# A change to a kernel

A Trainium2 kernel in Tile. Each change is traced through the code before it is run; then its result is given, and at the end why.

## The inputs

From the reference program:

~~~python
D_MODEL = 2048
BATCH = 1
SEQ = 512
DEPTH = 2
HEAD_DIM = 128
N_HEADS_NA = 6
N_HEADS_DIL = 6
N_HEADS_MEM = 4
W_NA = N_HEADS_NA * HEAD_DIM
W_DIL = N_HEADS_DIL * HEAD_DIM
W_MEM = N_HEADS_MEM * HEAD_DIM
MIX_WIDTH = W_NA + W_DIL + W_MEM
IN_SPLITS = (W_NA,) * 4 + (W_DIL,) * 4 + (W_MEM,) * 2
IN_COLS = sum(IN_SPLITS)
N_MEM = 256
GRID_W = 64
NA_WIN_ROWS = 8
NA_WIN_COLS = 16
NA_QCOL_BLOCK = 16
NA_KCOL_BLOCK = 32
DIL_CONFIGS = ((128, 1), (512, 4), (2048, 16))
ROPE_THETA = 10000.0
EPS = 1e-6
NEG = -1e30
SCALE = HEAD_DIM ** -0.5
kernel_name = "hybrid_natten_dilated_memory_encoder"
_drawn_inputs = setup_inputs
def setup_inputs(seed: int = 0) -> dict:
    key = jax.random.key(seed)
    ks = jax.random.split(key, 10)
    f32 = jnp.float32
    x = jax.random.normal(ks[0], (BATCH, SEQ, D_MODEL), f32)
    mem = jax.random.normal(ks[1], (BATCH, N_MEM, D_MODEL), f32)
    norm_g = 1.0 + 0.02 * jax.random.normal(ks[2], (DEPTH, D_MODEL), f32)
    w_in = jax.random.normal(ks[3], (DEPTH, D_MODEL, IN_COLS), f32) * D_MODEL ** -0.5
    na_rpb = 0.02 * jax.random.normal(ks[4], (DEPTH, N_HEADS_NA, 2 * NA_WIN_ROWS - 1, 2 * NA_WIN_COLS - 1), f32)
    mem_norm_g = 1.0 + 0.02 * jax.random.normal(ks[5], (D_MODEL,), f32)
    w_mem_kv = jax.random.normal(ks[6], (DEPTH, D_MODEL, 2 * W_MEM), f32) * D_MODEL ** -0.5
    w_out = jax.random.normal(ks[7], (DEPTH, MIX_WIDTH, D_MODEL), f32) * MIX_WIDTH ** -0.5
    final_g = 1.0 + 0.02 * jax.random.normal(ks[8], (D_MODEL,), f32)
    return {"x": x, "mem": mem, "norm_g": norm_g, "w_in": w_in, "na_rpb": na_rpb,
            "mem_norm_g": mem_norm_g, "w_mem_kv": w_mem_kv, "w_out": w_out, "final_g": final_g}
def setup_inputs(seed=0):
    import zlib
    import numpy as np
    out = dict(_drawn_inputs(seed))
    spreads = {}
    factors = {'norm_g': 8.0, 'na_rpb': 8.0, 'mem_norm_g': 8.0, 'final_g': 2.864}
    for name, (base, spread) in spreads.items():
        noise = np.random.default_rng([zlib.crc32(name.encode()), seed]).standard_normal(out[name].shape)
        drawn = base * np.exp(spread * noise) if base else spread * noise
        out[name] = __import__('jax').numpy.asarray(drawn.astype(out[name].dtype))
    for name, factor in factors.items():
        out[name] = (out[name] * factor).astype(out[name].dtype)
    return out
~~~

## The kernel

This version passes the check below.

~~~python
import math
from contextlib import ExitStack
import concourse.bass as bass
import concourse.tile as tile
from concourse import mybir
from concourse.masks import make_identity
from concourse._compat import with_exitstack
F32 = mybir.dt.float32
F32R = mybir.dt.float32r
I32 = mybir.dt.int32
BF16 = mybir.dt.bfloat16
AF = mybir.ActivationFunctionType
ALU = mybir.AluOpType
AX = mybir.AxisListType
PSUM = bass.MemoryType.PSUM
DRAM = bass.MemoryType.DRAM
P = 128
T = 512
D = 2048
KO = D // P
NL = 2
H_NA, H_DL, H_M = 6, 6, 4
NMEM = 256
SCALE = P ** -0.5
EPS = 1e-6
NEG = -1e30
W_HALF = 1024
AHEAD = 2
LAST = 2
NA_TIMES = (5.0, 1.3, 2.5)
DIL_TIMES = (7.0, 1.3, 3.0)
MEM_TIMES = (4.0, 0.7, 3.0)
FIRST_LOADS = (1, 3, 2, 2, 2, 2, 2, 2)
SEQ = (
    [("v", 0)]
    + [(s, h) for h in range(2) for s in ("naq", "nak")]
    + [("mk", h) for h in range(H_M)]
    + [("mv", 0)]
    + [("mq", h) for h in range(H_M)]
    + [(s, h) for h in range(2, 4) for s in ("naq", "nak")]
    + [("v", 1)]
    + [(s, h) for h in range(4, 6) for s in ("naq", "nak")]
    + [(s, h) for h in range(2) for s in ("dlq", "dlk")]
    + [("v", 2)]
    + [(s, h) for h in range(2, 6) for s in ("dlq", "dlk")]
    + [("g", j) for j in range(16)]
    + [("o", j) for j in range(16)]
)
MIX = [("m", h) for h in range(H_M)] + [("na", h) for h in range(H_NA)] + [("dl", h) for h in range(H_DL)]
NA_KB = [(0, 2), (0, 3), (1, 4), (2, 4)]
NA_OFF = [384, 0, 0, 640]
@with_exitstack
def hybrid_kernel(ctx: ExitStack, tc: tile.TileContext, xT, memT, gains, rpbw, wts, cs_tab, dil_tab, na_tab, outT):
    nc = tc.nc
    cpool = ctx.enter_context(tc.tile_pool(name="cpool", bufs=1))
    sb = ctx.enter_context(tc.tile_pool(name="sb", bufs=2))
    ps = ctx.enter_context(tc.tile_pool(name="ps", bufs=1, space=PSUM))
    dpool = ctx.enter_context(tc.tile_pool(name="dpool", bufs=1, space=DRAM))
    uid = [0]
    def nm(s):
        uid[0] += 1
        return f"{s}_{uid[0]}"
    def f32t(tag, bufs, n=T):
        return sb.tile([P, n], F32, tag=tag, bufs=bufs, name=nm(tag))
    def f32rt(tag, bufs, n=T):
        return sb.tile([P, n], F32R, tag=tag, bufs=bufs, name=nm(tag))
    def u32():
        return f32t("u", 68)
    def u32r():
        return f32rt("u", 68)
    def tmp(n=T):
        return sb.tile([P, T], F32, tag="tmp", bufs=4, name=nm("tmp"))[:, :n]
    def acc_bank():
        return ps.tile([P, T], F32, tag="acc", bufs=4, name=nm("acc"))
    def sc_bank():
        return ps.tile([P, T], F32, tag="sc", bufs=3, name=nm("sc"))
    def stat():
        return sb.tile([P, 1], F32, tag="stat", bufs=24, name=nm("stat"))
    ident = cpool.tile([P, P], F32, tag="ident", name="ident")
    make_identity(nc, ident)
    ones = cpool.tile([P, P], F32, tag="ones", name="ones")
    nc.gpsimd.memset(ones, 1.0)
    g_sb = cpool.tile([P, 4 * KO], F32, tag="g_sb", name="g_sb")
    nc.sync.dma_start(out=g_sb, in_=gains)
    dil_sb = cpool.tile([P, 7 * P], F32, tag="dil_sb", name="dil_sb")
    namask = cpool.tile([P, 7 * P], F32, tag="namask", name="namask")
    rope_c = cpool.tile([P, T], F32, tag="rope_c", name="rope_c")
    rope_s = cpool.tile([P, T], F32, tag="rope_s", name="rope_s")
    rstd = cpool.tile([P, T], F32, tag="rstd", name="rstd")
    rstd_tok = cpool.tile([P, 4], F32, tag="rstd_tok", name="rstd_tok")
    rstd_m = cpool.tile([P, NMEM], F32, tag="rstd_m", name="rstd_m")
    rstd_mtok = cpool.tile([P, 2], F32, tag="rstd_mtok", name="rstd_mtok")
    ssq = cpool.tile([P, T], F32, tag="ssq", name="ssq")
    xs = dpool.tile([KO, P, T], F32, tag="xs", name="xs")
    stream = []
    for layer in range(NL):
        at = 0
        for key in SEQ:
            tiles = 4 if key[0] in ("v", "mv") else 1
            if layer + 1 < NL or key not in [("o", j) for j in range(KO - LAST, KO)]:
                stream += [(layer, key, at + i // 2, i % 2) for i in range(2 * tiles)]
            at += tiles
    ready = []
    used = [0]
    first_loads = []
    def load_half(layer, at, half, pieces=1):
        raw, hi, lo = f32t("wr", 3, W_HALF), f32rt("wh", 3, W_HALF), f32rt("wl", 3, W_HALF)
        n = W_HALF // pieces
        for c in range(0, W_HALF, n):
            nc.sync.dma_start(out=raw[:, c:c + n], in_=wts[layer, at, :, half * W_HALF + c:half * W_HALF + c + n])
            split(raw[:, c:c + n], hi[:, c:c + n], lo[:, c:c + n])
        return hi, lo
    def next_half(layer, key):
        n = used[0]
        assert stream[n][:2] == (layer, key)
        while len(ready) < min(n + 1 + AHEAD, len(stream)):
            m = len(ready)
            if m < len(FIRST_LOADS):
                for _ in range(FIRST_LOADS[m]):
                    first_loads.pop(0)()
            ready.append(load_half(stream[m][0], stream[m][2], stream[m][3], 2 if m == 0 else 1))
        used[0] += 1
        w, ready[n] = ready[n], None
        return w
    def split(x, hi, lo):
        nc.scalar.copy(hi, x)
        nc.vector.tensor_tensor(lo, x, hi.bitcast(F32), ALU.subtract)
        return hi, lo
    def split_scaled(x, g, hi, lo):
        nc.scalar.activation(hi, x, AF.Copy, scale=g)
        nc.vector.scalar_tensor_tensor(lo, x, g, hi.bitcast(F32), ALU.mult, ALU.subtract)
        return hi, lo
    clock = [0.0]
    steps = []
    def pump():
        while steps and steps[0][0] <= clock[0]:
            steps.pop(0)[1]()
    def flush():
        while steps:
            steps.pop(0)[1]()
    def mm3(out, a, b, start, stop):
        nc.tensor.matmul(out, lhsT=a[0], rhs=b[0], start=start, stop=False)
        nc.tensor.matmul(out, lhsT=a[0], rhs=b[1], start=False, stop=False)
        nc.tensor.matmul(out, lhsT=a[1], rhs=b[0], start=False, stop=stop)
        clock[0] += 3 * out.shape[-1] / 2400.0
    def gemm_t(l, key, act, n=T):
        acc = acc_bank()
        for half in range(2):
            hi, lo = next_half(l, key)
            for k8 in range(8):
                ko = half * 8 + k8
                sl = slice(k8 * P, (k8 + 1) * P)
                mm3(acc[:, :n], (hi[:, sl], lo[:, sl]), act[ko], ko == 0, ko == KO - 1)
                pump()
        return acc
    def gemm_v(l, key, act, ntok, hook=None):
        accs = [acc_bank() for _ in range(ntok)]
        for q in range(8):
            hi, lo = next_half(l, key)
            if hook is not None:
                hook(q)
            for t in range(ntok):
                ts = slice(t * P, (t + 1) * P)
                for kk in range(2):
                    ko = 2 * q + kk
                    sl = slice(kk * 512, (kk + 1) * 512)
                    mm3(accs[t], (act[ko][0][:, ts], act[ko][1][:, ts]), (hi[:, sl], lo[:, sl]),
                        ko == 0, ko == KO - 1)
                    pump()
        return accs
    def add_square(src, first, n=T, acc=None):
        acc = ssq if acc is None else acc
        if first:
            nc.scalar.activation(acc[:, :n], src, AF.Square)
        else:
            sq = tmp(n)
            nc.scalar.activation(sq, src, AF.Square)
            nc.vector.tensor_tensor(acc[:, :n], acc[:, :n], sq, ALU.add)
    def rsqrt(out, src_ps, n):
        a = sb.tile([P, 4], F32, tag="rs", bufs=4, name=nm("rs"))[:, :n]
        nc.vector.tensor_scalar(a, src_ps, 1.0 / D, EPS, ALU.mult, ALU.add)
        u = sb.tile([P, 4], F32, tag="rs", bufs=4, name=nm("rs"))[:, :n]
        nc.vector.tensor_single_scalar(u.bitcast(I32), a.bitcast(I32), 1, op=ALU.logical_shift_right)
        nc.vector.tensor_scalar(out.bitcast(I32), u.bitcast(I32), -1.0, 1597463007.0, ALU.mult, ALU.add)
        for _ in range(3):
            nc.vector.tensor_tensor(u, out, out, ALU.mult)
            nc.vector.scalar_tensor_tensor(u, u, -0.5, a, ALU.mult, ALU.mult)
            nc.vector.scalar_tensor_tensor(out, u, 1.5, out, ALU.add, ALU.mult)
    def rms_scales(bc, tok, n, *accs):
        nt = n // P
        pt = sc_bank()
        for t in range(nt):
            for i, acc in enumerate(accs):
                nc.tensor.matmul(pt[:, t:t + 1], lhsT=acc[:, t * P:(t + 1) * P], rhs=ones[:, 0:1],
                                 start=i == 0, stop=i == len(accs) - 1)
        rsqrt(tok, pt[:, :nt], nt)
        pb = sc_bank()
        for t in range(nt):
            dg = sb.tile([P, P], F32, tag="dg", bufs=2, name=nm("dg"))
            nc.vector.tensor_scalar(dg, ident, tok[:, t:t + 1], None, ALU.mult)
            nc.tensor.matmul(pb[:, t * P:(t + 1) * P], lhsT=ones, rhs=dg, start=True, stop=True)
        if bc is not None:
            nc.scalar.copy(bc, pb[:, :n])
        return pb
    def attend(q, score, v, order, first, gap, wait):
        out = u32()
        probs, pts, bank = {}, {}, []
        def scores(qt):
            probs[qt] = score(qt)
        def transposes(n):
            tr = sc_bank()
            qs = order[n][1]
            w = len(qs) * P
            for i, (qt, col) in enumerate(qs):
                nc.tensor.transpose(tr[:, i * P:(i + 1) * P], probs[qt][:, col:col + P], ident)
            clock[0] += len(qs) * 0.107
            pts[n] = split(tr[:, :w], f32rt("pth", 2)[:, :w], f32rt("ptl", 2)[:, :w])
        def values(n):
            kt, qs = order[n]
            if n == 0:
                bank.append(ps.tile([P, T], F32, tag="pv", bufs=1, name=nm("pv")))
            c0 = qs[0][0] * P
            mm3(bank[0][:, c0:c0 + len(qs) * P], v[kt], pts.pop(n), n == 0, n == len(order) - 1)
            if n == len(order) - 1:
                nc.scalar.copy(out, bank[0])
        at = clock[0] + first
        for qt in range(4):
            steps.append((at, lambda qt=qt: scores(qt)))
            at += gap
        at += wait
        for n in range(len(order) + 1):
            if n < len(order):
                steps.append((at, lambda n=n: transposes(n)))
            if n > 0:
                steps.append((at, lambda n=n - 1: values(n)))
            at += 2 * gap
        steps.sort(key=lambda s: s[0])
        return out
    def softmax(s, w, neg_max, scale, src):
        l = stat()
        nc.scalar.activation(s[:, :w], src, AF.Exp, bias=neg_max, scale=scale, accum_out=l)
        r = stat()
        nc.vector.reciprocal(r, l)
        nc.vector.tensor_scalar(s[:, :w], s[:, :w], r, None, ALU.mult)
        return s
    def biased_scores(q, k, qt, k0, k1, bias):
        w = k1 - k0
        sc = sc_bank()
        qs = slice(qt * P, (qt + 1) * P)
        mm3(sc[:, :w], (q[0][:, qs], q[1][:, qs]), (k[0][:, k0:k1], k[1][:, k0:k1]), True, True)
        s = f32t("p", 4)
        neg_max = stat()
        nc.vector.tensor_tensor_reduce(out=s[:, :w], in0=sc[:, :w], in1=bias, scale=-1.0, scalar=3e38,
                                       op0=ALU.add, op1=ALU.min, accum_out=neg_max)
        return softmax(s, w, neg_max, -1.0, s[:, :w])
    def na_head(l, h, q, k, v):
        e = sb.tile([P, 384], F32, tag="e", bufs=2, name=nm("e"))
        nc.sync.dma_start(out=e, in_=rpbw[l, h])
        nab = sb.tile([P, 7 * P], F32, tag="nab", bufs=1, name=nm("nab"))
        ev = e.rearrange("p (r u c) -> p u r c", r=8, u=3)
        def score(cb):
            if cb == 0:
                for off, b0, nb in ((0, 0, 3), (384, 1, 2), (640, 0, 2)):
                    o = nab[:, off:off + nb * P].rearrange("p (u r c) -> p u r c", u=nb, r=8)
                    m = namask[:, off:off + nb * P].rearrange("p (u r c) -> p u r c", u=nb, r=8)
                    nc.gpsimd.tensor_tensor(o, ev[:, b0:b0 + nb], m, ALU.add)
            k0, k1 = NA_KB[cb]
            w = (k1 - k0) * P
            return biased_scores(q, k, cb, k0 * P, k1 * P, nab[:, NA_OFF[cb]:NA_OFF[cb] + w])
        order = []
        for kt in (0, 3, 1, 2):
            order.append((kt, [(cb, (kt - NA_KB[cb][0]) * P) for cb in range(4) if NA_KB[cb][0] <= kt < NA_KB[cb][1]]))
        return attend(q, score, v, order, *NA_TIMES)
    def dil_head(q, k, v):
        def score(qt):
            return biased_scores(q, k, qt, 0, T, dil_sb[:, (3 - qt) * P:(7 - qt) * P])
        return attend(q, score, v, [(kt, [(qt, kt * P) for qt in range(4)]) for kt in range(4)], *DIL_TIMES)
    def mem_head(q, mk, v):
        def score(qt):
            sc = sc_bank()
            qs = slice(qt * P, (qt + 1) * P)
            mm3(sc[:, :NMEM], (q[0][:, qs], q[1][:, qs]), mk, True, True)
            neg_max = stat()
            nc.vector.tensor_reduce(neg_max, sc[:, :NMEM], AX.X, ALU.max, negate=True)
            return softmax(f32t("p", 4), NMEM, neg_max, 1.0, sc[:, :NMEM])
        return attend(q, score, v, [(kt, [(qt, kt * P) for qt in range(4)]) for kt in range(2)], *MEM_TIMES)
    def act_tile(l, ko, x):
        return split_scaled(x, g_sb[:, l * KO + ko:l * KO + ko + 1], u32r(), u32r())
    xraw = []
    def load_x():
        x = f32t("p", 4)
        nc.sync.dma_start(out=x, in_=xT[len(xraw)])
        xraw.append(x)
    first_loads += [load_x] * KO
    act = []
    for l in range(NL):
        mem = []
        macc = sb.tile([P, NMEM], F32, tag="e", bufs=2, name=nm("macc")) if l == 0 else None
        def memory_tile():
            raw = u32()
            k2 = len(mem) // 2
            nc.sync.dma_start(out=raw.rearrange("p (k n) -> p k n", k=2),
                              in_=memT[2 * k2:2 * k2 + 2].rearrange("k p n -> p k n"))
            hi, lo = u32r(), u32r()
            for i in range(2):
                ko, c = 2 * k2 + i, slice(i * NMEM, (i + 1) * NMEM)
                mem.append(split_scaled(raw[:, c], g_sb[:, 2 * KO + ko:2 * KO + ko + 1], hi[:, c], lo[:, c]))
                if l == 0:
                    add_square(raw[:, c], ko == 0, NMEM, macc)
        def beside_first(q):
            if l == 0:
                for ko in range(len(act), min(2 * q + 4, KO)):
                    x = xraw[ko]
                    act.append(act_tile(0, ko, x))
                    add_square(x, ko == 0)
            if q == (6 if l == 0 else 1):
                rms_scales(rstd, rstd_tok, T, ssq)
        def qk_tile(key, scale):
            acc = gemm_t(l, key, act)
            t = u32()
            nc.vector.scalar_tensor_tensor(t, acc, scale, rstd, ALU.mult, ALU.mult)
            return split(t, u32r(), u32r())
        def rope_tile(key, scale):
            acc = gemm_t(l, key, act)
            t, u = u32(), tmp()
            nc.vector.scalar_tensor_tensor(t, acc, scale, rope_c, ALU.mult, ALU.mult)
            nc.vector.scalar_tensor_tensor(u[64:], acc[:64], scale, rope_s[:64], ALU.mult, ALU.mult)
            nc.vector.scalar_tensor_tensor(u[:64], acc[64:], scale, rope_s[64:], ALU.mult, ALU.mult)
            nc.vector.tensor_tensor(t, t, u, ALU.add)
            return split(t, u32r(), u32r())
        def v_split(accs, scales):
            out = []
            for t, acc in enumerate(accs):
                out.append(split_scaled(acc, scales[:, t:t + 1], u32r(), u32r()))
            return out
        def head_v(v, i):
            return [(hi[:, i * P:(i + 1) * P], lo[:, i * P:(i + 1) * P]) for hi, lo in v]
        def memory_heads():
            if l == 0:
                rms_scales(rstd_m, rstd_mtok, NMEM, macc)
            mk = []
            for h in range(H_M):
                if h % 2 == 0:
                    hi, lo = u32r(), u32r()
                t = tmp(NMEM)
                c = slice((h % 2) * NMEM, (h % 2 + 1) * NMEM)
                acc = gemm_t(l, ("mk", h), mem, NMEM)
                nc.vector.tensor_tensor(t, acc[:, :NMEM], rstd_m, ALU.mult)
                mk.append(split(t, hi[:, c], lo[:, c]))
            mv = v_split(gemm_v(l, ("mv", 0), mem, 2), rstd_mtok)
            for h in range(H_M):
                o["m", h] = mem_head(qk_tile(("mq", h), SCALE), mk[h], head_v(mv, h))
        o = {}
        for n in range(H_NA + H_DL):
            if n % 4 == 0:
                v = v_split(gemm_v(l, ("v", n // 4), act, 4, beside_first if n == 0 else None), rstd_tok)
                if n == 0:
                    if l == 0:
                        nc.sync.dma_start(out=namask, in_=na_tab)
                        nc.sync.dma_start(out=dil_sb, in_=dil_tab)
                    nc.sync.dma_start(out=rope_c, in_=cs_tab[0])
                    nc.sync.dma_start(out=rope_s, in_=cs_tab[1])
                    nc.gpsimd.tensor_tensor(rope_c, rope_c, rstd, ALU.mult)
                    nc.gpsimd.tensor_tensor(rope_s, rope_s, rstd, ALU.mult)
            if n == 2:
                memory_heads()
            if n < H_NA:
                q = qk_tile(("naq", n), SCALE)
                k = qk_tile(("nak", n), 1.0)
                for _ in range(4 if n < 2 else 0):
                    memory_tile()
                o["na", n] = na_head(l, n, q, k, head_v(v, n % 4))
            else:
                q = rope_tile(("dlq", n - H_NA), SCALE)
                k = rope_tile(("dlk", n - H_NA), 1.0)
                o["dl", n - H_NA] = dil_head(q, k, head_v(v, n % 4))
        mix = []
        for j, head in enumerate(MIX):
            acc = gemm_t(l, ("g", j), act)
            z, e = tmp(), tmp()
            nc.vector.tensor_tensor(z, acc, rstd, ALU.mult)
            nc.scalar.activation(e, z, AF.Exp, scale=-1.0)
            nc.vector.tensor_scalar(e, e, 1.0, None, ALU.add)
            nc.vector.reciprocal(e, e)
            y = o[head]
            nc.vector.tensor_tensor(y, y, z, ALU.mult)
            nc.vector.tensor_tensor(y, y, e, ALU.mult)
            mix.append(split(y, u32r(), u32r()))
        assert not steps
        act = []
        out = []
        for j in range(KO if l + 1 < NL else KO - LAST):
            old = f32t("p", 4)
            nc.sync.dma_start(out=old, in_=xT[j] if l == 0 else xs[j])
            acc = gemm_t(l, ("o", j), mix)
            x = u32()
            nc.vector.tensor_tensor(x, acc, old, ALU.add)
            add_square(x, j == 0)
            if l + 1 < NL:
                nc.sync.dma_start(out=xs[j], in_=x)
                act.append(act_tile(l + 1, j, x))
            else:
                nc.scalar.activation(x, x, AF.Copy, scale=g_sb[:, 3 * KO + j:3 * KO + j + 1])
                out.append(x)
    cols = range(KO - LAST, KO)
    olds, ws = [], []
    for j in cols:
        old = f32t("p", 4)
        nc.sync.dma_start(out=old, in_=xs[j])
        olds.append(old)
        ws.append([])
        for c in range(4):
            raw = u32()
            nc.sync.dma_start(out=raw, in_=wts[NL - 1, 80 - KO + j, :, c * T:(c + 1) * T])
            ws[-1].append(split(raw, u32r(), u32r()))
        out.append(u32())
    n = T // 2
    spans = [slice(0, n), slice(n, T)]
    squares = [[ssq[:, ts]] for ts in spans]
    def project(half, i):
        ts, j = spans[half], cols[i]
        acc = acc_bank()
        for ko in range(KO):
            w, sl = ws[i][ko // 4], slice(ko % 4 * P, (ko % 4 + 1) * P)
            mm3(acc[:, :n], (w[0][:, sl], w[1][:, sl]), (mix[ko][0][:, ts], mix[ko][1][:, ts]), ko == 0, ko == KO - 1)
        x = out[j][:, ts]
        nc.vector.tensor_tensor(x, acc[:, :n], olds[i][:, ts], ALU.add)
        sq = tmp(n)
        nc.scalar.activation(sq, x, AF.Square)
        squares[half].append(sq)
        nc.scalar.activation(x, x, AF.Copy, scale=g_sb[:, 3 * KO + j:3 * KO + j + 1])
    def scales(half):
        return rms_scales(None, rstd_tok[:, 2 * half:2 * half + 2], n, *squares[half])
    def finish(half, bc):
        ts = spans[half]
        for j, x in enumerate(out):
            nc.vector.tensor_tensor(x[:, ts], x[:, ts], bc[:, :n], ALU.mult)
            queue = nc.sync if j % 2 == 0 else nc.scalar
            queue.dma_start(out=outT[j][:, ts], in_=x[:, ts])
    project(0, 0)
    project(0, 1)
    project(1, 0)
    bc = scales(0)
    project(1, 1)
    finish(0, bc)
    finish(1, scales(1))
ROWS, GRID_W, CB = 8, 64, 16
def _tables(np):
    tok = np.arange(T).reshape(ROWS, 4, CB).transpose(1, 0, 2).reshape(T)
    half = P // 2
    inv = np.power(np.float32(10000.0), -np.arange(half, dtype=np.float32) / np.float32(half)).astype(np.float32)
    ang = tok.astype(np.float32)[None, :] * inv[:, None]
    cos, sin = np.cos(ang).astype(np.float32), np.sin(ang).astype(np.float32)
    cs = np.stack([np.concatenate([cos, cos]), np.concatenate([sin, -sin])])
    r, c = np.divmod(np.arange(P), CB)
    dlt = ((r[None, None] - r[:, None, None]) * GRID_W + (np.arange(7)[None, :, None] - 3) * CB
           + c[None, None] - c[:, None, None])
    n = (np.abs(dlt) <= 64).astype(int) + ((dlt % 4 == 0) & (np.abs(dlt) <= 256)) + (dlt % 16 == 0)
    dil = np.array([NEG, 0.0, math.log(2.0), math.log(3.0)], np.float32)[n].reshape(P, 7 * P)
    na = []
    for cb, blocks in ((1, (0, 1, 2)), (0, (0, 1)), (3, (2, 3))):
        col = cb * CB + c
        start = np.clip(col - CB // 2, 0, GRID_W - CB)
        for kb in blocks:
            kc = kb * CB + c
            ok = (kc[None] >= start[:, None]) & (kc[None] < start[:, None] + CB)
            na.append(np.where(ok, 0.0, NEG).astype(np.float32))
    return tok, cs, dil, np.concatenate(na, axis=1)
def _layout(np, i):
    tok, cs, dil, na = _tables(np)
    w_in, w_kv, w_out = (np.asarray(i[k], np.float32) for k in ("w_in", "w_mem_kv", "w_out"))
    start = {}
    at = 0
    for name, width in zip(("naq", "nak", "nav", "nag", "dlq", "dlk", "dlv", "dlg", "mq", "mg"),
                           (768,) * 8 + (512,) * 2):
        start[name] = at
        at += width
    wts = np.empty((NL, 80, P, D), np.float32)
    for l in range(NL):
        at = 0
        vcols = np.concatenate([w_in[l][:, start["nav"]:start["nav"] + 768],
                                w_in[l][:, start["dlv"]:start["dlv"] + 768]], axis=1)
        rows = np.concatenate([np.arange(P) + {"m": 12, "na": 0, "dl": 6}[s] * P + h * P for s, h in MIX])
        for s, j in SEQ:
            if s in ("v", "mv"):
                a = w_kv[l][:, 512:] if s == "mv" else vcols[:, j * 512:(j + 1) * 512]
                wts[l, at:at + 4] = a.reshape(4, 4, P, 512).transpose(0, 2, 1, 3).reshape(4, P, D)
                at += 4
                continue
            if s == "mk":
                a = w_kv[l][:, j * P:(j + 1) * P]
            elif s == "o":
                a = w_out[l][rows, j * P:(j + 1) * P]
            elif s == "g":
                head, h = MIX[j]
                c0 = start[head + "g"] + h * P if head != "m" else start["mg"] + h * P
                a = w_in[l][:, c0:c0 + P]
            else:
                a = w_in[l][:, start[s] + j * P:start[s] + (j + 1) * P]
            wts[l, at] = a.reshape(KO, P, P).transpose(1, 0, 2).reshape(P, D)
            at += 1
    gains = np.concatenate([np.asarray(g, np.float32).reshape(KO, P).T for g in
                            (i["norm_g"][0], i["norm_g"][1], i["mem_norm_g"], i["final_g"])], axis=1)
    pad = np.pad(np.asarray(i["na_rpb"], np.float32), ((0, 0), (0, 0), (0, 0), (16, 16)))
    rpbw = np.stack([pad[:, :, 7 - r:15 - r, 15 - c:63 - c] for r in range(ROWS) for c in range(CB)],
                    axis=2).reshape(NL, H_NA, P, ROWS * 48)
    return {
        "xT": np.ascontiguousarray(np.asarray(i["x"], np.float32)[0][tok].T).reshape(KO, P, T),
        "memT": np.ascontiguousarray(np.asarray(i["mem"], np.float32)[0].T).reshape(KO, P, NMEM),
        "gains": np.ascontiguousarray(gains),
        "rpbw": np.ascontiguousarray(rpbw),
        "wts": wts,
        "cs": np.ascontiguousarray(cs),
        "dil": np.ascontiguousarray(dil),
        "na": np.ascontiguousarray(na),
    }, tok
def kernel(**inputs):
    import numpy as np
    import concourse.bacc as bacc
    from concourse.bass_utils import run_bass_kernel_spmd
    arrays, tok = _layout(np, inputs)
    nc = bacc.Bacc("TRN2", target_bir_lowering=False, num_devices=1, dynamic_dma_scratch_size=1024)
    feeds, args = {}, []
    for name, a in arrays.items():
        feeds[f"in_{name}"] = a
        args.append(nc.dram_tensor(f"in_{name}", a.shape, F32, kind="ExternalInput").ap())
    args.append(nc.dram_tensor("outT", (KO, P, T), F32, kind="ExternalOutput").ap())
    with tile.TileContext(nc) as tc:
        hybrid_kernel(tc, *args)
    r = run_bass_kernel_spmd(nc, [feeds], core_ids=[0])
    got = np.asarray(r.results[0]["outT"]).reshape(D, T)
    out = np.empty((1, T, D), np.float32)
    out[0, tok] = got.T
    return out
~~~

## The check

Each version is built for the chip and then run in the instruction-level simulator with its race detector on. The run must end, and the outputs must be finite and agree with the reference within bounds. A version can fail by a data race, a semaphore race, a deadlock, NaN or inf, wrong values, a read of memory that it has not written, or a refusal by the build. The simulator fills memory that was never written with NaN and refuses most reads of bytes that still belong to an earlier tile. Tile gives a tile its slot at its first write; tiles of one tag take their slots in the order in which the code first writes them, while other ready work may be reordered; a deadlock over slots is found when the kernel is built.

## Change 1, to the kernel above

~~~diff
--- before.py
+++ after.py
@@ -25,7 +25,9 @@
 EPS = 1e-6
 NEG = -1e30
 W_HALF = 1024
-AHEAD = 2
+AHEAD = 4
+W_BUFS = 5
+U_BUFS = 56
 LAST = 2
 NA_TIMES = (5.0, 1.3, 2.5)
 DIL_TIMES = (7.0, 1.3, 3.0)
@@ -65,9 +67,9 @@
     def f32rt(tag, bufs, n=T):
         return sb.tile([P, n], F32R, tag=tag, bufs=bufs, name=nm(tag))
     def u32():
-        return f32t("u", 68)
+        return f32t("u", U_BUFS)
     def u32r():
-        return f32rt("u", 68)
+        return f32rt("u", U_BUFS)
     def tmp(n=T):
         return sb.tile([P, T], F32, tag="tmp", bufs=4, name=nm("tmp"))[:, :n]
     def acc_bank():
@@ -104,7 +106,7 @@
     used = [0]
     first_loads = []
     def load_half(layer, at, half, pieces=1):
-        raw, hi, lo = f32t("wr", 3, W_HALF), f32rt("wh", 3, W_HALF), f32rt("wl", 3, W_HALF)
+        raw, hi, lo = f32t("wr", W_BUFS, W_HALF), f32rt("wh", W_BUFS, W_HALF), f32rt("wl", W_BUFS, W_HALF)
         n = W_HALF // pieces
         for c in range(0, W_HALF, n):
             nc.sync.dma_start(out=raw[:, c:c + n], in_=wts[layer, at, :, half * W_HALF + c:half * W_HALF + c + n])
~~~

### Trace

1. The diff, hunk by hunk.
   - Constants: `AHEAD` goes 2→4. `W_BUFS = 5` and `U_BUFS = 56` are new.
   - `u32`/`u32r`: tag `u` goes from 68 to 56 slots of [128, 512] fp32.
   - `load_half`: tags `wr`, `wh`, `wl` go from 3 to 5 slots of [128, 1024] fp32.
   - No bank, shape or operand changes.

2. Does space still close? The three weight tags gain 3 × 2 × 4 KiB = 24 KiB per partition. Tag `u` loses 12 × 2 KiB = 24 KiB. The net is 0 bytes, so space is as before.

3. Does the deeper weight ring outrun its slots? `while len(ready) < min(n + 1 + AHEAD, len(stream))` makes the first call load halves 0–4, which fill 5 slots. At n=1 it loads half 5, which takes half 0's slot, and half 0's matmuls are already in the code. A middle trip n loads half n+4 into the slot of half n-1. At the end, `len(stream)` caps the loop. This closes.

4. Do the early x loads block? The first call now pops 1+3+2+2+2 = 10 `load_x` into tag `p`, which has 4 slots.
   - x4 waits for x0. Its readers are in `beside_first(0)`, which handles ko 0–3 and needs only `g_sb`, `u` slots and `ssq`.
   - x8 and x9 wait for x4 and x5, read in `beside_first(1)`.
   - Those readers need no weight half, and the halves sit in other tags, so ready work can pass the waiting loads.
   - `xraw[ko]` exists by the time it is read, since x loads now come earlier than before. The list entries sum to 16.
   - This closes.

5. Do 56 `u` slots hold what is live at once? Count for layer 0.
   - `act_tile(... u32r(), u32r())` for 16 ko gives 32 tiles, all read up to the last `gemm_t(l, ("g", j), act)`.
   - `v_split` of group 0 gives 4 × 2 = 8, total 40. These are read by `values` of heads 0 to 3.
   - Head 0's q and k add 4, total 44. Four `memory_tile()` calls add 8 (hi and lo each), total 52, with a passing `raw` making 53. That fits.

6. Head 1. The `naq` 1 gemm advances the clock by 16 × 3 × 512/2400 = 10.24, so head 0's scores (5.0 to 8.9) fall inside it and free its q and k.
   - Live: 32 + 8 + 8 memory = 48, then q and k of head 1 make 52.
   - Four more memory tiles add 8, giving 60 before counting head 0's `out` or a `raw`.
   - This already exceeds 56.

7. Can reordering rescue step 6 by running head 1's scores early and freeing its q and k? Those scores take `sc` banks after `pt` and `pb` of `rms_scales(rstd_m, rstd_mtok, NMEM, macc)`, which `memory_heads` writes before the next gemm pumps any step. `pt` reads `macc`, and `macc` needs `add_square(raw[:, c], ...)` of all eight memory tiles. The last `raw` tiles wait for `u` slots, and tiles of tag `sc` are first written in code order. So the scores cannot move ahead of the memory tiles. The cycle is closed: memory tile → slot of q, k → head 1's scores → `pt` → `macc` → memory tile.

8. Does the finding depend on that schedule argument? Drop q, k and outputs entirely: act 32 + v 8 + mem 16 = 56, every slot.
   - The next `u` demand is `hi, lo = u32r(), u32r()` for `mk`, first written after `gemm_t(l, ("mk", h), mem, NMEM)`.
   - `mem` stays needed until `gemm_v(l, ("mv", 0), mem, 2)`, and the four `mk` gemms come before that.
   - `act` is needed through the gates. The v tiles are needed by heads 2 and 3, whose q and k are later `u` tiles.
   - Nothing among the 56 can be released without a later `u` write, and those wait behind `mk`. No order helps.

9. Does 68 agree with this count? 56 + one or two finished outputs + 4 `mk` + 4 `mv` is about 66, plus temporaries, which fits 68 narrowly. The constant was near the true peak. Cutting 12 removes slots in use.

10. Remaining places: the tail's `ws` adds 16 split tiles plus `raw`, beside mix 32 and out 16, which is 64 and again above 56. It is reached later.

11. Weighing: space, weight ring and x loads hold. The `u` tag is short during the memory tiles of layer 0 on every schedule, before any race or wrong value could appear. The slots wait on one another, a cycle found when the kernel is built. The forecast is a slot deadlock.

Verdict before the run: it deadlocks (chance of passing: 2 in 100).

### Result

The version deadlocked.

~~~text
DeadlockException: Deadlock detected!
Tile e_572_2508 (needed by I-2509, InstDMACopy from kernel.py::260) is waiting for a slot of tag 'e' of pool 'sb' (bufs=2); all of that tag's slots are held by e_516_2275, macc_1_85.
Tile nab_517_2277 (needed by I-2310, InstTensorTensor from kernel.py::268) is waiting for a slot of tag 'nab' of pool 'sb' (bufs=1); all of that tag's slots are held by nab_237_1033.
Tile u_222_991 (needed by I-993, InstActivation from kernel.py::132) is waiting for a slot of tag 'u' of pool 'sb' (bufs=56); all of that tag's slots are held by u_100_439, u_113_532, u_114_533, u_115_536, u_116_537, u_117_540, u_118_541, u_119_544, u_120_545, u_142_690, u_143_691, u_146_702, u_147_703, u_151_716, u_152_717, u_156_730, u_157_731, u_162_745, u_191_860, u_192_861, u_214_971, u_215_972, u_217_977, u_218_978, u_221_989, u_31_143, u_32_144, u_33_148, u_34_149, u_36_155, u_37_156, u_39_162, u_40_163, u_47_203, u_48_204, u_50_210, u_51_211, u_58_251, u_59_252, u_61_258, u_62_259, u_6 [cut]
Tile wh_294_1285 (needed by I-1288, InstTensorCopy from kernel.py::128) is waiting for a slot of tag 'wh' of pool 'sb' (bufs=5); all of that tag's slots are held by wh_173_793, wh_205_914, wh_253_1095, wh_281_1211, wh_288_1248.
Tile acc_314_1419 (needed by I-1427, InstMatmult from kernel.py::144) is waiting for a slot of tag 'acc' of pool 'ps' (bufs=4); all of that tag's slots are held by acc_248_1063, acc_261_1143, acc_286_1246, acc_301_1329.
Tile wr_322_1457 (needed by I-1460, InstDMACopy from kernel.py::112) is waiting for a slot of tag 'wr' of pool 'sb' (bufs=5); all of that tag's slots are held by wr_293_1284, wr_302_1330, wr_311_1382, wr_316_1421, wr_319_1439.
If the tiles on a line above must be live at the same time, raise bufs= for their tag or give some of them another tag.
  line 530, in kernel: with tile.TileContext(nc) as tc:
~~~

## Trying a fix

Steps 6 to 8 found this: `u_222_991` waits at I-993, an `InstActivation`, for tag `u` with bufs=56; its holder list is cut. `macc_1_85` still held in tag `e` fits step 7. `U_BUFS = 56` is the fault; its slots must come from the weight split rings.

~~~diff
--- before.py
+++ after.py
@@ -28,5 +28,6 @@
 AHEAD = 4
 W_BUFS = 5
-U_BUFS = 56
+SPLIT_BUFS = 2
+U_BUFS = 68
 LAST = 2
 NA_TIMES = (5.0, 1.3, 2.5)
@@ -107,5 +108,5 @@
     first_loads = []
     def load_half(layer, at, half, pieces=1):
-        raw, hi, lo = f32t("wr", W_BUFS, W_HALF), f32rt("wh", W_BUFS, W_HALF), f32rt("wl", W_BUFS, W_HALF)
+        raw, hi, lo = f32t("wr", W_BUFS, W_HALF), f32rt("wh", SPLIT_BUFS, W_HALF), f32rt("wl", SPLIT_BUFS, W_HALF)
         n = W_HALF // pieces
         for c in range(0, W_HALF, n):
~~~

Tag `u` regains 68 slots. Weight tags use 5 + 2 + 2 = 9 slots of 4 KiB, as originally, so space is unchanged and raw loads stay four ahead. The risk is that early splits now wait: half n+2 needs half n's matmuls, coded after it. Those matmuls need no later split, and raw half n+4 needs only half n-1's split, so no cycle appears. Chance of passing: 88 in 100.

The patched version passed the check.

The run confirms that 68 `u` slots with two split slots build and pass; the patched version was not run on a chip. The patch cures the fault and keeps `AHEAD = 4` and five raw slots. It shortens split-ahead to one half: `wh` and `wl` hold two halves, against five in change 1 and three before. "must come from the weight split rings" is too strong: one `wr` slot would pay for two `u` slots.

## Why change 1 failed

The deciding rule is stated with the check: a tile takes its slot at its first write, and tiles of one tag are first written in code order. So the full `u` tag held up the memory tiles, while the scores that would free head 1's q and k waited for their squares. Before the change, 68 slots covered the `mk` and `mv` phases, where code order holds at most 63 tiles.

On a chip. The build stops while the instructions are being ordered, so no program exists and nothing reaches a chip.

The trace in hindsight. The cause was right. Steps 6 and 7 decided it. Step 4 is false in "needs only `g_sb`, `u` slots and `ssq`": for ko 1 to 3 `add_square` also takes a `tmp` tile, which is released after its add, so the step's conclusion stands. Step 8 is false in "Nothing among the 56 can be released without a later `u` write": the four `mk` gemms and the `mv` gemm write only `acc` banks and the four `tmp` tiles, so they could finish and release the 16 `mem` tiles. Its conclusion holds for another reason: without q and k, the eighth memory tile still needs 32 + 8 + 1 + 14 + 3 = 58 slots.

Step 9 is false in "about 66, plus temporaries". `mv` is first written after its `gemm_v`, when the 16 `mem` tiles are finished, so the `mk` phase sets the count there: 56 + 2 + 4 = 62, or in code order 56 + 1 + 2 + 4 = 63 at the first `mk` pair, with one output and head 1's q and k still held.

Step 10 is false in treating "64" as tiles that must be live together. The four `project` calls have four `acc` banks, so their matmuls need not wait for the last two `out` tiles. The tail with 56 slots was not run; the patched version, with 68, does not test it.

To carry over. When a change cuts the slots of a shared tag, count the tiles live at each phase's peak, and check which releases wait behind a later first write in the same tag or another one. Leave out tiles first written only after their predecessors' last reads.
